# A change to a kernel

A Trainium2 kernel in Tile. Each change is traced through the code before it is run; then its result is given, and at the end why.

## The inputs

From the reference program:

~~~python
D_MODEL = 1024
BATCH = 1
SEQ = 1024
DEPTH = 1
EPS = 1e-6
GMLP_WIDTH = 768
GMLP_GROUPS = 4
GMLP_GROUP_DIM = GMLP_WIDTH // GMLP_GROUPS
GMLP_CHUNK = 128
HEAD_DIM = 64
HEADS_PER_GROUP = 4
DILATED_GROUPS = ((128, 1), (512, 4), (2048, 16))
N_ATTN_GROUPS = 3
N_ATTN_HEADS = N_ATTN_GROUPS * HEADS_PER_GROUP
ATTN_WIDTH = N_ATTN_HEADS * HEAD_DIM
ATTN_OUT_WIDTH = HEADS_PER_GROUP * HEAD_DIM
ATTN_BLOCK = 128
ROPE_THETA = 500000.0
ROT_DIM = HEAD_DIM // 4
N_BRANCHES = 2
IN_WIDTH = 2 * GMLP_WIDTH + 3 * ATTN_WIDTH + N_BRANCHES * D_MODEL
D_FF = 2816
CONV_WIDTH = 3
kernel_name = "hybrid_gmlp_dilated_attn_convffn"
_drawn_inputs = setup_inputs
def setup_inputs(seed: int = 0) -> dict:
    key = jax.random.key(seed)
    ks = jax.random.split(key, 16)
    f32 = jnp.float32
    nrm = lambda k, shape, scale: jax.random.normal(k, shape, f32) * scale
    return {
        "x": nrm(ks[0], (BATCH, SEQ, D_MODEL), 1.0),
        "positions": jnp.broadcast_to(jnp.arange(SEQ, dtype=jnp.int32), (BATCH, SEQ)),
        "mix_norm_g": 1.0 + nrm(ks[1], (DEPTH, D_MODEL), 0.02),
        "w_in": nrm(ks[2], (DEPTH, D_MODEL, IN_WIDTH), D_MODEL ** -0.5),
        "gmlp_norm_g": 1.0 + nrm(ks[3], (DEPTH, GMLP_WIDTH), 0.02),
        "w_spatial": nrm(ks[4], (DEPTH, GMLP_GROUPS, GMLP_CHUNK, GMLP_CHUNK), GMLP_CHUNK ** -0.5),
        "b_spatial": 1.0 + nrm(ks[5], (DEPTH, GMLP_GROUPS, GMLP_CHUNK), 0.1),
        "w_branch_a": nrm(ks[6], (DEPTH, GMLP_WIDTH, D_MODEL), GMLP_WIDTH ** -0.5),
        "w_branch_b": nrm(ks[7], (DEPTH, ATTN_OUT_WIDTH, D_MODEL), ATTN_OUT_WIDTH ** -0.5),
        "w_out": nrm(ks[8], (DEPTH, D_MODEL, D_MODEL), D_MODEL ** -0.5),
        "ffn_norm_g": 1.0 + nrm(ks[9], (DEPTH, D_MODEL), 0.02),
        "w_up": nrm(ks[10], (DEPTH, D_MODEL, 2 * D_FF), D_MODEL ** -0.5),
        "conv_w": nrm(ks[11], (DEPTH, CONV_WIDTH, D_FF), CONV_WIDTH ** -0.5),
        "conv_b": nrm(ks[12], (DEPTH, D_FF), 0.01),
        "w_down": nrm(ks[13], (DEPTH, D_FF, D_MODEL), D_FF ** -0.5),
        "final_norm_g": 1.0 + nrm(ks[14], (D_MODEL,), 0.02),
    }
def setup_inputs(seed=0):
    import zlib
    import numpy as np
    out = dict(_drawn_inputs(seed))
    spreads = {}
    factors = {'mix_norm_g': 4.562,
     'gmlp_norm_g': 8.0,
     'ffn_norm_g': 11.238,
     'conv_b': 31.624,
     'final_norm_g': 8.244}
    for name, (base, spread) in spreads.items():
        noise = np.random.default_rng([zlib.crc32(name.encode()), seed]).standard_normal(out[name].shape)
        drawn = base * np.exp(spread * noise) if base else spread * noise
        out[name] = __import__('jax').numpy.asarray(drawn.astype(out[name].dtype))
    for name, factor in factors.items():
        out[name] = (out[name] * factor).astype(out[name].dtype)
    return out
~~~

## The kernel

This version passes the check below. Parts that the changes do not touch are left out, as marked.

~~~python
from contextlib import ExitStack
from fractions import Fraction
import numpy as np
import concourse.bass as bass
import concourse.tile as tile
from concourse import mybir
from concourse._compat import with_exitstack
from concourse.masks import make_identity
F32 = mybir.dt.float32
F32R = mybir.dt.float32r
BF16 = mybir.dt.bfloat16
I32 = mybir.dt.int32
AF = mybir.ActivationFunctionType
ALU = mybir.AluOpType
PSUM = bass.MemoryType.PSUM
DRAM = bass.MemoryType.DRAM
P = 128
S = 1024
D = 1024
NB = S // P
KT = D // P
HALF = 512
GW = 768
NCT = GW // P
NH = 4
HD = 64
DFF = 2816
NFF = DFF // P
EPS = 1e-6
NEG = -1.0e30
ROT = 16
# ... lines 32 to 38 stand in the diff
    pi = Fraction(
        31415926535897932384626433832795028841971693993751058209749445923078164062862, 10**76
    )
    rest = 1 / (2 * pi)
    parts = []
    for i in range(n):
        unit = Fraction(1, 2 ** (14 + 12 * i))
        c = (rest / unit).__floor__()
        parts.append(float(c * unit))
        rest -= c * unit
    return parts
def input_pairs():
    def by_dim(off, g, dims):
        return [off + 256 * g + 64 * h + d for d in dims for h in range(NH)]
# ... lines 53 to 55 left out
    for p in range(3):
        pairs.append(("zv", p))
# ... lines 58 to 65 left out
    for dt in (0, 1, 2, 3, "zu", 4, 5, 6, 7):
        if dt == "zu":
            for p in range(3):
                pairs.append(("zu", p))
                cols += run(OFF_U + 256 * p, 256)
        else:
            pairs.append(("ga", dt))
# ... lines 73 to 75 left out
def block_kernel(
    ctx: ExitStack,
# ... lines 78 to 93 left out
):
# ... lines 95 to 101 left out
    const = ctx.enter_context(tc.tile_pool(name="const", bufs=1))
    small = ctx.enter_context(tc.tile_pool(name="small", bufs=4))
    r_stack, g0_stack = ExitStack(), ExitStack()
    rpool = r_stack.enter_context(tc.tile_pool(name="rpool", bufs=1, side="right"))
    g0pool = g0_stack.enter_context(
        tc.tile_pool(name="g0pool", bufs=1, side="right", reuse_waits="tile")
    )
    ps_acc = ctx.enter_context(tc.tile_pool(name="ps_acc", bufs=3, space=PSUM))
    ps_tr = ctx.enter_context(tc.tile_pool(name="ps_tr", bufs=2, space=PSUM))
    dram = ctx.enter_context(tc.tile_pool(name="dram", bufs=1, space=DRAM))
# ... lines 112 to 114 left out
    ident = const.tile([P, P], F32, name="ident")
    mhalf = const.tile([P, 1], F32, name="mhalf")
    chan = const.tile([P, 8 + NCT + 4 * NFF + KT], F32, name="chan")
    lower, upper = slice(0, HALF), slice(HALF, D)
    QK = KT // 2
    NK = NFF // 2
# ... lines 121 to 126 left out
    def tr_tile(name):
        return ps_tr.tile([P, HALF], F32, name=name, tag="tr")
# ... lines 129 to 134 left out
    def to_parts(hi, lo, src, lo_eng):
        nc.scalar.activation(hi, src, AF.Copy)
        fn = lambda: lo_eng.tensor_tensor(lo, src, f32(hi), ALU.subtract)
        if written[0] and lo_eng is nc.vector:
            waiting.append(fn)
# ... lines 140 to 142 left out
        for _ in range(min(n, len(waiting))):
            waiting.pop(0)()
    def write_order():
        stack = ExitStack()
        stack.enter_context(
# ... lines 148 to 151 left out
    def end_order(stack):
        low(len(waiting))
        written[0] = False
        stack.close()
    def rms_scale(name, src, width, junk):
        ms = small.tile([P, 1], F32, name=f"ms_{name}", tag="ms")
        nc.scalar.activation(junk, src, AF.Square, accum_out=ms)
        me = small.tile([P, 1], F32, name=f"me_{name}", tag="me")
        nc.gpsimd.tensor_scalar(me, ms, 1.0 / width, EPS, ALU.mult, ALU.add)
        rs = small.tile([P, 1], F32, name=f"rs_{name}", tag="rs")
        nc.gpsimd.tensor_tensor(rs, me, mhalf, ALU.pow)
        return rs
    def load_broadcast(dst, src):
        nc.sync.dma_start(dst, src.partition_broadcast(P).rearrange("q o d -> q (o d)"))
    clock = [0]
    pending = {}
    def after(lag, fn, first=False):
        due = pending.setdefault(clock[0] + lag, [])
        due.insert(0 if first else len(due), fn)
# ... lines 171 to 177 left out
    pe_order = ExitStack()
    pe_order.enter_context(tc.manual_schedule(engines={mybir.EngineType.PE}))
# ... lines 180 to 187 left out
    PAIRS, _ = input_pairs()
    NP_IN = len(PAIRS)
    w_stack, c_in, cx_stack, x_stack = ExitStack(), ExitStack(), ExitStack(), ExitStack()
    yc = w_stack.enter_context(tc.tile_pool(name="yc", bufs=1))
    wt = w_stack.enter_context(tc.tile_pool(name="wt", bufs=5))
    cpool = c_in.enter_context(tc.tile_pool(name="cpool", bufs=1))
    cxp = cx_stack.enter_context(tc.tile_pool(name="cxp", bufs=1))
    xp = x_stack.enter_context(tc.tile_pool(name="xp", bufs=1))
    ps_d_stack = ExitStack()
    ps_d = ps_d_stack.enter_context(tc.tile_pool(name="ps_d0", bufs=3, space=PSUM))
    YC = yc.tile([P, 2, 1024], F32, name="YC")
    X = xp.tile([P, 8, 1024], F32, name="X")
    C = [cpool.tile([P, 2, 1024], F32, name=f"C{i}") for i in range(2)]
    C.append(cxp.tile([P, 2, 1024], F32, name="C2"))
# ... lines 202 to 208 left out
    def in_load(n, which):
        st = wt.tile([P, KT, P], F32, name=f"wr_{n}_{which}", tag="wr")
        nc.sync.dma_start(st, w_in[2 * n + which])
        raws[n, which] = st
    def weight_sums(st_a, st_v, t3s, key, name, t3_tile, sum_eng):
        if name == "P6":
            b11, b12, b22 = (flat(x) for x in (st_a[:, :QK], st_v[:, :QK], st_v[:, QK:]))
            t3s[key] = t3_tile()
            sum_eng.tensor_tensor(t3s[key], b22, b12, ALU.subtract)
            nc.vector.tensor_tensor(b12, b12, b11, ALU.subtract)
            nc.vector.tensor_tensor(b11, b22, b12, ALU.subtract)
        elif name == "P4":
            b21, t2 = flat(st_a[:, QK:]), flat(st_a[:, :QK])
            sum_eng.tensor_tensor(b21, b21, t2, ALU.subtract)
    def weight_src(st_a, st_v, t3s, key, name):
        if name == "P7":
            return t3s.pop(key).rearrange("p (k c) -> p k c", k=QK)
        st = st_a if name in ("P1", "P2", "P6", "P4") else st_v
        return st[:, QK:] if name in ("P2", "P4", "P3") else st[:, :QK]
# ... lines 228 to 237 left out
    def in_split(n, name):
# ... lines 239 to 243 left out
        return (
            lambda: nc.scalar.activation(op[:, 0], src, AF.Copy),
            lambda: nc.vector.tensor_tensor(op[:, 1], src, f32(op[:, 0]), ALU.subtract),
# ... lines 247 to 254 left out
    in_order = [(FIRST, name) for name in ("P1", "P2", "P6", "P7", "P5", "P4")]
    in_order += [(FIRST + 1, "P1"), (FIRST, "P3")]
    in_order += [(FIRST + 1, name) for name in ("P2", "P6", "P7", "P5", "P4", "P3")]
    for n in range(FIRST + 2, NP_IN):
        in_order += [(n, name) for name in ("P1", "P6", "P2", "P7", "P5", "P4", "P3")]
    in_ready = {"load": 0, "op": 0}
    def in_ahead(i, far, look):
        while in_ready["load"] < min(i + far, len(in_order)):
            n, name = in_order[in_ready["load"]]
            if name == "P1" or name == "P6":
                in_load(n, int(name == "P6"))
            in_ready["load"] += 1
# ... lines 267 to 272 left out
    swap0 = wt.tile([P, S], F32, name="ones", tag="swap", bufs=1)
# ... lines 274 to 279 left out
    rows_of = [
        [C[2][:, 0], C[2][:, 1], YC[:, 0], YC[:, 1]], [C[1 + b // 2][:, b % 2] for b in range(4)]
# ... lines 282 to 289 left out
    def load_lead(kt, cs=slice(0, HALF)):
        nc.sync.dma_start(lead_w[kt][:, cs], w_lead[kt, :, cs])
    load_lead(0, slice(0, 256))
    load_x(0, (0,))
    load_lead(0, slice(256, HALF))
    pos = lent[:, 11 * NB * (ROT // 2) :][:, 0:NB].bitcast(I32)
# ... lines 296 to 306 left out
    make_identity(nc, ident)
    warm = acc_tile("warm")
    def warm_up(n):
        for _ in range(n):
            nc.tensor.matmul(warm[:, :P], ident, ident, start=True, stop=True)
    mss, rss = {}, {}
    gate = small.tile([P, 1], F32, name="gate", tag="gate", bufs=1)
    def square_row(h, b):
        if b == 0:
            mss[h] = small.tile([P, 4], F32, name=f"ms_x{h}", tag="ms4", bufs=2)
# ... lines 317 to 319 left out
    def root(h):
        me = small.tile([P, 4], F32, name=f"me_x{h}", tag="me4", bufs=2)
        rs = rss[h] = small.tile([P, 4], F32, name=f"rs_x{h}", tag="rs4", bufs=2)
        for cs in (slice(0, 3), slice(3, 4)):
            n = cs.stop - cs.start
            nc.gpsimd.tensor_scalar(me[:, cs], mss[h][:, cs], 1.0 / D, EPS, ALU.mult, ALU.add)
            nc.gpsimd.tensor_tensor(rs[:, cs], me[:, cs], mhalf.to_broadcast([P, n]), ALU.pow)
    dgs = [YC[:, i, upper] for i in range(2)]
    def diagonal(h):
        for b in range(4):
            dg, rs = dgs[h][:, b * P : (b + 1) * P], rss[h][:, b : b + 1]
            nc.vector.tensor_scalar(dg, ident, rs, (-1.0, 1.0)[h], ALU.mult, ALU.mult)
    def spread(h):
        bc = tr_tile(f"rs_bc{h}")
# ... lines 334 to 344 left out
    def in_left(name, k):
# ... lines 346 to 351 left out
        if name in NEGATED:
            return (
                lambda: nc.scalar.activation(hi, src, AF.Copy, scale=-1.0),
                lambda: nc.vector.scalar_tensor_tensor(
                    lo, src, -1.0, f32(hi), ALU.mult, ALU.subtract
                ),
            )
        return (
            lambda: nc.scalar.activation(hi, src, AF.Copy),
            lambda: nc.vector.tensor_tensor(lo, src, f32(hi), ALU.subtract),
# ... lines 362 to 370 left out
    def raw_left(h, kt, n=2):
# ... lines 372 to 377 left out
        return (
            lambda: nc.scalar.activation(hi, xs, AF.Copy),
            lambda: nc.vector.tensor_tensor(lo, xs, f32(hi), ALU.subtract),
        )
    def scale_x(h, kt, bc):
        xs = x_half(kt, h)
        nc.vector.scalar_tensor_tensor(xs, xs, chan[:, kt : kt + 1], bc, ALU.mult, ALU.mult)
# ... lines 385 to 398 left out
    def c_half(n, i, h):
        kind, g = PAIRS[n]
# ... lines 401 to 406 left out
    def in_turn(n, ap):
        kind, g = PAIRS[n]
# ... lines 409 to 411 left out
    FUNC = {"zv": AF.Gelu, "zu": AF.Gelu}
    LEFT = {"P1": "A11", "P2": "A12", "P6": "S2", "P7": "S3", "P5": "S1", "P4": "A22", "P3": "S4"}
    SHARED = {"P2": "P1", "P4": "P7", "P3": "P5"}
    in_banks = {}
    held = []
    def in_product(n, name):
# ... lines 418 to 420 left out
        elif name == "P1" or n >= 3:
# ... lines 422 to 426 left out
        for i, (w, a, kt) in enumerate(HIGH_FIRST):
# ... lines 428 to 435 left out
        if (n, name) == (FIRST, "P4"):
            held.append(lambda: in_evict(n, name, acc))
# ... lines 438 to 441 left out
    def in_evict(n, name, acc):
        kind, _ = PAIRS[n]
        func = FUNC.get(kind, AF.Copy)
        src = in_turn(n, acc)
        c11, c12, c21, c22 = (c_half(n, i, h) for h in range(2) for i in range(2))
        add = nc.vector.tensor_tensor
        def final(i, h, t):
            if func != AF.Copy:
                nc.scalar.activation(t, t, func)
            in_final(n, i, h)
        if name == "P1":
            nc.scalar.activation(c12, src, AF.Copy)
        elif name == "P6":
            add(c12, c12, src, ALU.add)
        elif name == "P2":
# ... lines 457 to 460 left out
        elif name == "P5":
# ... lines 462 to 471 left out
    def lead_op(kt, a, cs=slice(0, HALF)):
        arena, row = LEAD_ROWS[kt // QK]
        return two(arena, row + kt % QK)[:, a, cs]
    def lead_parts(kt, cs=slice(0, HALF)):
        hi, lo, src = lead_op(kt, 0, cs), lead_op(kt, 1, cs), lead_w[kt][:, cs]
        gain = chan[:, kt : kt + 1]
        return (
            lambda: nc.scalar.activation(hi, src, AF.Copy, scale=gain),
            lambda: nc.vector.scalar_tensor_tensor(
                lo, src, gain, f32(hi), ALU.mult, ALU.subtract
            ),
        )
    def lead_pass(b, kt, p, cs=slice(0, HALF)):
# ... lines 485 to 497 left out
    def lead_step(blocks, kt, cs=slice(0, HALF)):
        for p in range(3):
            for b in blocks:
# ... lines 501 to 503 left out
    def lead_final(b):
        h, c = divmod(b, 4)
        nc.scalar.activation(
            lead_value(b), lead_banks[b], AF.Gelu, scale=rss[h][:, c : c + 1]
        )
    mixd = dram.tile([NCT, P, S], F32, name="mixd")
    gated = dram.tile([2, KT, P, S], F32, name="gated")
    qkd = {(g, o): dram.tile([256, S], F32, name=f"{o}d{g}") for g in GROUPS for o in "qk"}
    zv = {}
    def in_final(n, i, h):
        kind, p = PAIRS[n]
        ct = c_tile(n)
        hs = slice(h * HALF, (h + 1) * HALF)
        if kind == "zv":
            if (i, h) in ((0, 1), (1, 0)):
                for bb in range(2):
                    after(5 + bb if h else 4 + bb, lambda b=4 * h + 2 * bb: turn_v(ct, b))
            if (i, h) == (1, 0):
                for b in range(NB):
                    after(7 + 2 * b, lambda b=b: norm_v(b))
                    after(12 + 2 * b, lambda b=b: spatial(b))
# ... lines 525 to 529 left out
        elif kind == "qc":
            if (i, h) == (1, 0):
                for t, o in enumerate("qk"):
# ... lines 533 to 536 left out
        elif kind == "ga":
            nc.sync.dma_start(gated[i, p, :, hs], ct[:, i, hs])
        else:
            c = 2 * p + i
            ys = ya[:, c, hs]
            nc.vector.tensor_tensor(ys, ys, ct[:, i, hs], ALU.mult)
    def turn_v(ct, b):
        pt = tr_tile(f"vt_{b}")
        for k in range(4):
            o = (b + k // 2) * P
            nc.tensor.transpose(pt[:, k * P : (k + 1) * P], ct[:, k % 2, o : o + P], ident)
        nc.scalar.activation(
            zv["V"][:, b : b + 2], pt.rearrange("p (b c) -> p b c", b=2), AF.Copy
        )
    ms_lead = small.tile([P, NB], F32, name="ms_lead", tag="ms8", bufs=1)
    def square_lead(bs):
        junk = tr_tile(f"sq_{bs[0]}")
# ... lines 554 to 558 left out
        nc.gpsimd.tensor_scalar(ms, ms, 1.0 / GW, EPS, ALU.mult, ALU.add)
    def norm_v(b):
        v = zv["V"][:, b]
        ms = small.tile([P, 1], F32, name=f"ms_v{b}", tag="ms")
        nc.scalar.activation(zv["junk"], v, AF.Square, accum_out=ms)
        me = small.tile([P, 1], F32, name=f"me_v{b}", tag="me")
        nc.gpsimd.tensor_scalar(me, ms, 1.0 / GW, None, ALU.mult)
        nc.gpsimd.tensor_tensor(me, me, ms_lead[:, b : b + 1], ALU.add)
        rs = small.tile([P, 1], F32, name=f"rs_v{b}", tag="rs")
        nc.gpsimd.tensor_tensor(rs, me, mhalf, ALU.pow)
        def scale():
            for t in (lead_value(b), v):
                nc.vector.tensor_scalar(t, t, rs, None, ALU.mult)
        after(2, scale)
    def spatial(b):
# ... lines 574 to 578 left out
        def place(c):
            k, i = where[c]
            os = slice(i * P, (i + 1) * P)
            return vs[k][:, os], pm[k][:, os]
        for c in order:
            k = where[c][0]
            if k not in pm:
                pm[k] = tr_tile(f"pm_{b}_{k}")
            v, acc = place(c)
            if c % 3 == 1:
                for s in range(2):
                    hs = slice(s * 64, s * 64 + 64)
                    nc.tensor.matmul(
                        acc[hs], v[:, hs], wspT[:, (c * 2 + s) // 3, :], start=True, stop=True
# ... lines 593 to 595 left out
        for c in order:
            v, acc = place(c)
            nc.vector.scalar_tensor_tensor(
                v, acc, chan[:, 8 + c : 9 + c], b_bc[:, c, :], ALU.mult, ALU.add
# ... lines 600 to 606 left out
    def open_zv():
        zp = zv["pool"]
        zv["V"] = zp.tile([P, NB, 256], F32, name="V")
# ... lines 610 to 613 left out
        for c in range(2 * NCT):
            g = c * 64 // 192
            nc.sync.dma_start(
                b_bc[(c % 2) * 64 : (c % 2) * 64 + 64, c // 2, :],
                b_spatial[0, g : g + 1, :].partition_broadcast(64).rearrange("q o t -> q (o t)"),
# ... lines 619 to 631 left out
    def turned(n):
        sw = wt.tile([P, S], F32, name=f"swap_{n}", tag="swap", bufs=1)
        t = c_tile(n)[:, 0]
        for r in (0, 64):
            nc.sync.dma_start(sw[r : r + 64], t[64 - r : 128 - r])
        def rope():
            _, g = PAIRS[n]
            for h in range(2):
                def part(ap):
                    hs = slice(h * HALF, (h + 1) * HALF)
                    if not g:
                        return ap[:, hs]
                    r = 4 if g == 1 else 8
                    return ap.rearrange("p (r b j) -> p b r j", r=r, b=2)[:, h]
                cos, sin = (in_turn(n, YC[:, i, h * HALF : (h + 1) * HALF]) for i in range(2))
                nc.vector.tensor_tensor(part(sw), part(sw), sin, ALU.mult)
                nc.vector.tensor_tensor(part(t), part(t), cos, ALU.mult)
                nc.vector.tensor_tensor(part(t), part(t), part(sw), ALU.add)
# ... lines 650 to 664 stand in the diff
            if self.has_prev:
                self.halves = sorted((T - 1, T), key=lambda t: t % KSLOTS)
            self.parts = (0, 1) if self.has_prev else (1,)
            self.blocks = [(h, s) for h in range(NH) for s in self.parts]
            self.name = f"{g}_{T}"
# ... lines 670 to 676 stand in the diff
                    nc.sync.dma_start(t[half * 64 : half * 64 + 64], src)
                got.append(t)
            self.q_raw, self.k_raw = got
        def turn(self):
            qs = self.qs = at.tile([P, NH, P], F32R, name=f"qs_{self.name}", tag="qs", bufs=1)
            nc.scalar.activation(qs, self.q_raw, AF.Copy)
            nc.vector.tensor_tensor(
                qs[64:P], self.q_raw[64:P], f32(qs[64:P]), ALU.subtract
            )
            to_parts(kring[:, self.slot, 0], kring[:, self.slot, 1], self.k_raw, nc.vector)
        def score(self):
            name = self.name
            sc = ps_x.tile([P, 2, 2, 256], F32, name=f"sc_{name}", tag="sc")
            s0, s1 = (t % KSLOTS for t in self.halves)
            for h in range(NH):
                dst = sc[:, h % 2, h // 2, :]
                if self.has_prev:
                    for part in range(2):
                        keys = kring[:, s0 : s1 + 1 : s1 - s0, part, h, :]
                        nc.tensor.matmul(
                            dst, self.qs[:, h, :], keys, start=part == 0, stop=part == 1
                        )
# ... lines 699 to 707 stand in the diff
                o = 0 if self.halves[0] < self.T else P
                mk = mask[:, o : o + 256]
            else:
                mk = mask[:, P : 2 * P]
            if not self.has_prev:
                nc.vector.tensor_tensor(
                    pr_t[:, :, 0:P].rearrange("p (b a) t -> p a b t", a=2), sc[:, :, :, P:256],
                    mk.unsqueeze(1).unsqueeze(1).to_broadcast([P, 2, 2, P]), ALU.add,
                )
            for h in range(NH):
                nc.vector.tensor_tensor_reduce(
                    out=pr_t[:, h, lo:256],
                    in0=sc[:, h % 2, h // 2, 0 : 256 - lo],
                    in1=mk if self.has_prev else pr_t[:, h, 0:P],
                    op0=ALU.add,
                    op1=ALU.max,
                    scale=1.0,
# ... lines 725 to 739 stand in the diff
                pp = tr_tile(f"pp_{self.name}_{q}")
                for i, (h, s) in enumerate(self.blocks[q : q + 4]):
                    nc.tensor.transpose(
                        pp[:, i * P : (i + 1) * P], self.pr[:, h, s * P : (s + 1) * P], ident
                    )
                dst = pT[:, q : q + 4, :]
                src = pp.rearrange("p (i t) -> p i t", i=4)
                if q == 0:
                    nc.scalar.activation(dst, src, AF.Copy)
                else:
# ... lines 750 to 821 stand in the diff
            after(s + 13, self.product)
    def attention(g, ct):
        vts = {}
        def turn_v(T):
            pt = tr_tile(f"avt_{g}_{T}")
            for k in range(4):
                o = (T + k // 2) * P
                nc.tensor.transpose(pt[:, k * P : (k + 1) * P], ct[:, k % 2, o : o + P], ident)
            vt = at.tile([P, 2, 256], F32, name=f"v_{g}_{T}", tag="vt", bufs=4)
            nc.scalar.activation(vt, pt.rearrange("p (t c) -> p t c", t=2), AF.Copy)
# ... lines 832 to 846 stand in the diff
        nc.gpsimd.memset(sign[:, 1::2], -1.0)
        for m in (mask[:, 0:P], mask[:, 2 * P : 3 * P]):
            nc.gpsimd.affine_select(
                out=m, in_=m, compare_op=ALU.is_ge, fill=NEG,
                base=0, pattern=[[1, P]], channel_multiplier=-1,
            )
        def causal(m):
            nc.gpsimd.affine_select(
                out=m, in_=m, compare_op=ALU.is_ge, fill=NEG,
                base=0, pattern=[[-1, P]], channel_multiplier=1,
            )
        def parity_mask():
            pg = tr_tile("pg")
            nc.tensor.matmul(pg[:, :P], sign, sign, start=True, stop=True)
            nc.vector.tensor_scalar(mask2, pg[:, :P], 1.0, -0.5 * NEG, ALU.subtract, ALU.mult)
            causal(mask2)
        causal(mask[:, P : 2 * P])
        after(8, parity_mask)
    wsum = {n: dram.tile([NK, P, HALF], F32, name=f"w{n}") for n in ("T1", "T2", "T3", "T4")}
    wd_raw = {}
    wd = ya = None
    def w_quarter(j, k, kt):
        return w_down_t[:, j * NK + kt, k * HALF : (k + 1) * HALF]
    def wd_load(kt):
        if kt < NK:
            for j in range(2):
                for k in range(2):
                    t = wd.tile([P, HALF], F32, name=f"wd{j}{k}_{kt}", tag=f"wd{j}{k}")
                    nc.sync.dma_start(t, w_quarter(j, k, kt))
                    wd_raw[kt, j, k] = t
    def wd_sums(kt):
# ... lines 878 to 880 left out
        for dst, a, b, op in (
            (b22, b22, b12, ALU.subtract), (b12, b12, b11, ALU.subtract),
            (b11, b22, b11, ALU.add), (b21, b21, b11, ALU.subtract),
# ... lines 884 to 887 left out
    def y_parts(h):
        hs = slice(h * HALF, (h + 1) * HALF)
        for c in range(8):
            t = two(R, 8 * h + c)
            to_parts(t[:, 0], t[:, 1], ya[:, c, hs] if c < NCT else YC[:, c - NCT, hs], nc.vector)
    wstaged, wunits, gates, merged = {}, {}, {}, {}
    def load_b(dt):
        st, cs = wstaged[dt], slice(dt * P, (dt + 1) * P)
        nc.sync.dma_start(st[:, 0:6, :], wa_t[:, :, cs])
        nc.sync.dma_start(st[:, 6:8, :], wb_t[:, :, cs])
# ... lines 898 to 901 left out
    def prep_b(dt):
        if dt < KT:
            his, los = [], []
            for hf in range(2):
                if dt < 2:
                    i = counts["in_op"]
                    counts["in_op"] += 1
                    arena, row = G1, 4 + i % OPS_IN
                else:
                    arena, row = WB_ROWS[dt][hf]
                op = arena[:, row, :].rearrange("p (a k c) -> p a k c", a=2, k=QK)
                hi, lo = op[:, 0], op[:, 1]
                to_parts(hi, lo, wstaged[dt][:, hf * 4 : hf * 4 + 4, :], nc.vector if dt < 2 else nc.gpsimd)
# ... lines 915 to 921 stand in the diff
    def rot_bank(name):
        if not rot_halves:
            t = ps_x.tile([P, 2, HALF], F32, name=name, tag="sc")
            rot_halves.extend((t[:, 1], t[:, 0]))
        return rot_halves.pop()
    def beginning():
        nc.scalar.dma_start(chan, per_channel)
        chain, wide, turns = rot_tables(
            nc, lent, [[YC[:, i, lower], YC[:, i, upper]] for i in range(2)],
            rot_bank, ident, pos, YC,
        )
        def some(n):
            for _ in range(min(n, len(chain))):
                chain.pop(0)()
        halves, first, then = (slice(0, 256), slice(256, HALF)), range(4), range(4, 8)
        nc.scalar.activation(gate, mhalf, AF.Gelu)
        warm_up(9)
        both(lead_parts(0, halves[0]), raw_left(0, 0, 1), lead_parts(0, halves[1]))
        for cs in halves:
            lead_step(first, 0, cs)
        for kt in range(1, QK):
            both(raw_left(0, kt, 1))
            both(lead_parts(kt))
            lead_step(first, kt)
# ... lines 946 to 950 left out
        lead_step(first, 4)
        lead_step(first, 5)
# ... lines 953 to 960 left out
        for p in range(3):
            if p == 1:
                bc0 = spread(0)
            for b in first:
# ... lines 965 to 967 left out
        for b in first:
# ... lines 969 to 989 left out
        for hi, _ in a11:
# ... lines 991 to 999 left out
        for _, lo in a11:
            lo()
        for hi, _ in a12:
# ... lines 1003 to 1007 left out
        for _, lo in a12:
# ... lines 1009 to 1011 left out
        square_lead(first)
# ... lines 1013 to 1018 left out
        in_product(FIRST, "P1")
# ... lines 1020 to 1028 left out
        for hi, _ in s3:
# ... lines 1030 to 1038 left out
    def meanwhile(i):
# ... lines 1040 to 1060 left out
        elif i == 3:
# ... lines 1062 to 1067 left out
            split_of(FIRST + 1, "P1")
            late[FIRST + 1, "P1"][0]()
        elif i == 4:
            late[FIRST + 1, "P1"][1]()
# ... lines 1072 to 1078 left out
            x_stack.close()
            zv["pool"] = zv_stack.enter_context(
                tc.tile_pool(name="zvp", bufs=1, reuse_waits="tile")
# ... lines 1082 to 1099 left out
        elif i == 13:
            for fn in wide[4:10]:
                fn()
        elif i == 14:
            for fn in wide[10:]:
                fn()
        elif i in (15, 16, 17, 18):
            turns.pop(0)()
    ordered = ExitStack()
    ordered.enter_context(
        tc.manual_schedule(engines={mybir.EngineType.DVE, mybir.EngineType.Activation})
    )
    some, steps_left, wide, turns, a22, s3 = beginning()
    for i, (n, name) in enumerate(in_order):
# ... lines 1114 to 1119 stand in the diff
        if i:
            in_product(n, name)
        if (n, name) == (FIRST + 1, "P5"):
            sums_ahead(i)
        meanwhile(i)
        if i == ORDERED:
            ordered.close()
        if n == 2 and name == "P3":
            ps_d_stack.close()
            ps_x = ps_x_stack.enter_context(
                tc.tile_pool(name="ps_x", bufs=1, space=PSUM, reuse_waits="tile")
            )
        if PAIRS[n] == ("v", GROUPS[0]) and name == "P6":
            while pending:
                tick()
            zv_stack.close()
            cx_stack.close()
            open_attention()
        if PAIRS[n] == ("ga", 3) and name == "P3":
# ... lines 1139 to 1147 stand in the diff
            wd_step += 1
        if n == NP_IN - 1 and name == "P1":
            for dt in range(2):
                wstaged[dt] = wt.tile([P, KT, P], F32, name=f"wbs_{dt}", tag="wr")
                load_b(dt)
        if n == NP_IN - 1 and name == "P6":
            y_parts(0)
        if n == NP_IN - 1 and name == "P7":
            y_parts(1)
    drain()
    prep_b(0)
    prep_b(1)
    ya_stack.close()
    c_in.close()
    w_stack.close()
    b_stack, wp_stack, c_stack = ExitStack(), ExitStack(), ExitStack()
    big = ctx.enter_context(tc.tile_pool(name="big", bufs=1, reuse_waits="tile"))
    Y = big.tile([P, 8, 1024], F32, name="Y")
    tp = b_stack.enter_context(tc.tile_pool(name="tp", bufs=4, reuse_waits="tile"))
    leadp = c_stack.enter_context(tc.tile_pool(name="leadp", bufs=1, reuse_waits="tile"))
    lead = leadp.tile([P, 3, 1024], F32R, name="lead", tag="lead")
    wp = wp_stack.enter_context(tc.tile_pool(name="wp", bufs=4, reuse_waits="tile"))
    ps_d = ctx.enter_context(tc.tile_pool(name="ps_d", bufs=3, space=PSUM, reuse_waits="tile"))
# ... lines 1171 to 1190 left out
    def chan_major(acc, unit, h, kts):
        for n, kt in enumerate(kts):
            for i, (a, b) in enumerate(PASSES):
# ... lines 1194 to 1204 left out
    osum = {n: dram.tile([P, QK, HALF], F32, name=f"o{n}") for n in ("T1", "T2", "T3", "T4")}
# ... lines 1206 to 1208 left out
    def wo_load(kt):
        for n, t in enumerate(wo_quarters(kt)):
            c = (n % 2) * HALF
            nc.sync.dma_start(t, w_out_t[:, (n // 2) * QK + kt, c : c + HALF])
    def wo_sums(kt):
        b11, b12, b21, b22 = wo_quarters(kt)
        for dst, a, b, op in (
            (b22, b22, b12, ALU.subtract), (b12, b12, b11, ALU.subtract),
            (b11, b22, b11, ALU.add), (b21, b21, b11, ALU.subtract),
# ... lines 1218 to 1227 left out
    def mix_sums(kt):
        a11, a12, a21, a22 = (mix_quarter(i, j, kt) for i in range(2) for j in range(2))
        tt, sub = nc.vector.tensor_tensor, ALU.subtract
        return (
            lambda: tt(a22, a21, a22, ALU.add),
            lambda: tt(a21, a11, a21, sub),
            lambda: tt(a11, a22, a11, sub),
            lambda: tt(a12, a12, a11, sub),
# ... lines 1236 to 1239 left out
    OSEQ = ("P1", "P2", "P6", "P5", "P3", "P7", "P4")
    B_OF = {"P1": "B11", "P2": "B21", "P6": "T2", "P7": "T3", "P5": "T1", "P4": "T4", "P3": "B22"}
    out_raw, out_ops = {}, {}
    out_done = {"load": 0, "op": 0}
    def out_load(q, st):
# ... lines 1245 to 1251 left out
        nc.sync.dma_start(st, src)
        out_raw[q] = st
# ... lines 1254 to 1272 left out
    def merge(dt, h, pa, pb):
        gt = gates[dt, h]
        nc.vector.tensor_tensor(gt[:, 0, :], gt[:, 0, :], pa, ALU.mult)
        nc.vector.tensor_tensor(gt[:, 1, :], gt[:, 1, :], pb, ALU.mult)
# ... lines 1277 to 1304 left out
    for q in range(2):
        st = wp.tile([P, 8, P], F32, name=f"wos_{q}", tag="wbs", bufs=2)
        out_load(q, st.rearrange("p (k a) c -> p k (a c)", k=2))
# ... lines 1308 to 1353 left out
    wp_stack.close()
    wq = c_stack.enter_context(tc.tile_pool(name="wq", bufs=4, reuse_waits="tile"))
# ... lines 1356 to 1360 left out
    x1d = dram.tile([S, D], F32, name="x1d")
    gd = dram.tile([NFF, P, S], F32, name="gd")
    gsum = {n: dram.tile([NK, P, HALF], F32, name=f"g{n}") for n in ("S1", "S2", "S3")}
# ... lines 1364 to 1367 left out
    def up_load(ff, which):
        st = wq.tile([P, KT, P], F32, name=f"up_{which}_{ff}", tag="upst", bufs=5)
        nc.sync.dma_start(st, w_up[which * NFF + ff])
        upst[ff, which] = st
# ... lines 1372 to 1375 left out
    order = [(ff, name) for name in ("P1", "P2") for ff in LEADS]
    order += [(ff, name) for ff in LEADS[:2] for name in ("P6", "P7", "P5", "P4", "P3")]
    for ff in range(3, NFF):
        ahead = [(ff + 1, "P1"), (ff + 1, "P2")] if ff < NFF - 1 else []
        order += [(ff, "P6"), *ahead[:1], (ff, "P7"), (ff, "P5"), *ahead[1:], (ff, "P4"), (ff, "P3")]
    last_p2 = order.index((NFF - 1, "P2"))
# ... lines 1382 to 1389 left out
    def up_op(ff, name):
        if name == "P5":
# ... lines 1392 to 1396 left out
        lo_eng = nc.vector if name in ("P2", "P5", "P4") or (ff in LEADS and name == "P1") else free
# ... lines 1398 to 1402 left out
    ready = {"load": 0, "op": 0}
    def up_ahead(loads, opened):
        while ready["load"] < min(loads, len(order)):
            ff, name = order[ready["load"]]
            if name in ("P1", "P6"):
                up_load(ff, int(name == "P6"))
            ready["load"] += 1
# ... lines 1410 to 1417 left out
    def turn_h(b, bank):
        xn = xns.pop(b)
        for c in range(2):
            pt = bank(f"ht_{b}_{c}")
            for k in range(4):
                nc.tensor.transpose(
                    pt[:, k * P : (k + 1) * P], xn[c][:, k * P : (k + 1) * P], ident
# ... lines 1425 to 1427 left out
            nc.vector.tensor_tensor(
                dst.rearrange("p (k t) -> p k t", k=4),
                pt.rearrange("p (k t) -> p k t", k=4),
                gain.unsqueeze(2).to_broadcast([P, 4, P]),
                ALU.mult,
# ... lines 1433 to 1436 left out
    def out_ahead(loads, opened):
        while out_done["load"] < min(loads, 14):
            q = out_done["load"]
            if q >= 2:
                st = wq.tile([P, KT, P], F32, name=f"wos_{q}", tag="upst", bufs=5)
                out_load(q, st.rearrange("p (k a) c -> p k (a c)", k=2))
            out_done["load"] += 1
# ... lines 1444 to 1471 left out
    def out_result(name, blk, acc):
        q11, q12, q21, q22 = quarters(blk)
        tt = nc.vector.tensor_tensor
# ... lines 1475 to 1662 left out
        add = nc.vector.tensor_tensor
# ... lines 1664 to 1693 left out
    steps = [(j, kt) for j in range(7) for kt in range(NK)]
# ... lines 1695 to 1702 left out
    def down_load(s):
# ... lines 1704 to 1706 left out
        got = []
# ... lines 1708 to 1731 left out
    def sums_h(b):
        tt, sub = nc.vector.tensor_tensor, ALU.subtract
# ... lines 1734 to 1741 left out
    def beginning_up():
        tt = nc.vector.tensor_tensor
# ... lines 1744 to 1850 left out
    for i, (ff, name) in enumerate(order):
# ... lines 1852 to 1877 left out
        if i == last_p2:
            g0_stack.close()
            dr = dr_stack.enter_context(
                tc.tile_pool(name="dr", bufs=16, side="right", reuse_waits="tile")
# ... lines 1882 to 1951 left out
    def down_done(name, blk, acc):
        q11, q12 = Y[:, blk, lower], Y[:, blk, upper]
        q21, q22 = Y[:, 4 + blk, lower], Y[:, 4 + blk, upper]
        tt = nc.vector.tensor_tensor
# ... lines 1956 to 1985 left out
    for j, name in enumerate(SEQ):
# ... lines 1987 to 1992 left out
        for kt in range(together):
# ... lines 1994 to 1996 left out
            if s == 3:
# ... lines 1998 to 2001 left out
                dp = ctx.enter_context(tc.tile_pool(name="dp", bufs=2, reuse_waits="tile"))
# ... lines 2003 to 2024 left out
    before = EPS
# ... lines 2026 to 2029 left out
        before = me[:, i : i + 1]
# ... lines 2031 to 2033 left out
def rot_tables(nc, lent, wides, bank, ident, pos, out):
    NF = ROT // 2
    W = NB * NF
    ang, sn, cs = (lent[:, i * W : (i + 1) * W] for i in range(3))
    both, pr, s, n = (lent[:, (3 + 2 * i) * W : (5 + 2 * i) * W] for i in range(4))
# ... lines 2039 to 2044 left out
    steps, spreads = [], []
# ... lines 2046 to 2061 left out
    def halves():
# ... lines 2063 to 2080 left out
        nc.scalar.activation(cs, s0, AF.Sin, scale=two_pi)
    steps.append(sines)
    def widen(i, c, rep):
        nc.scalar.activation(
# ... lines 2085 to 2088 left out
            scale=-1.0 if i == 1 and rep < 2 else 1.0,
# ... lines 2090 to 2094 left out
    def turn(i, c):
        pt = bank(f"rot_{i}_{c}")
# ... lines 2097 to 2122 left out
def kernel(**inputs):
# ... lines 2124 to 2128 left out
    for name in _INS:
        a = np.ascontiguousarray(laid[name])
        arrays[f"in_{name}_dram"] = a
        args.append(
            nc.dram_tensor(
# ... lines 2134 to 2136 left out
    for i, (shape, dtype) in enumerate(_OUTS):
        dt = mybir.dt.from_np(np.dtype(dtype))
        args.append(nc.dram_tensor(f"out_{i}_dram", shape, dt, kind="ExternalOutput").ap())
# ... lines 2140 to 2143 left out
~~~

## The check

Each version is built for the chip and then run in the instruction-level simulator with its race detector on. The run must end, and the outputs must be finite and agree with the reference within bounds. A version can fail by a data race, a semaphore race, a deadlock, NaN or inf, wrong values, a read of memory that it has not written, or a refusal by the build. The simulator fills memory that was never written with NaN and refuses most reads of bytes that still belong to an earlier tile. Tile gives a tile its slot at its first write; tiles of one tag take their slots in the order in which the code first writes them, while other ready work may be reordered; a deadlock over slots is found when the kernel is built.

## Change 1, to the kernel above

~~~diff
--- before.py
+++ after.py
@@ -32,7 +32,7 @@
 OFF_U, OFF_V, OFF_Q, OFF_K, OFF_VV, OFF_G = 0, 768, 1536, 2304, 3072, 3840
 GROUPS = (1, 2, 0)
 FIRST = 2
-UW = NH * HD + 2 * NH
+SW = 2 * NH
 KSLOTS = 2
 INV_FREQ = [float(np.float32(500000.0 ** (-i / ROT))) for i in range(0, ROT, 2)]
 def inv_two_pi_parts(n):
@@ -650,15 +650,19 @@
             for r, o, d0 in ((0, "q", 0), (32, "k", 0), (64, "q", 32), (96, "k", 32)):
                 nc.sync.dma_start(qkd[g, o][d0 : d0 + 32, :], t[r : r + 32])
         after(12, rope)
-    scratch = {g: dram.tile([S, UW], F32, name=f"scr{g}") for g in (1, 2)}
+    scratch = {g: dram.tile([S, SW], F32, name=f"scr{g}") for g in (1, 2)}
+    summed_d = {g: dram.tile([256, S], F32, name=f"od{g}") for g in (1, 2)}
+    share_d = dram.tile([3 * NH, S], F32, name="share")
+    def by_channel(t):
+        return t.rearrange("(c p) s -> p c s", p=P)
     def scratch_rows(g, T):
         if g == 1:
             r, bb = T // 2, T % 2
             return scratch[1][bb * HALF + r : (bb + 1) * HALF : 4, :]
         return scratch[2][T::8, :]
     class Attend:
-        def __init__(self, g, T, vts):
-            self.g, self.T, self.vts = g, T, vts
+        def __init__(self, g, T, vts, out):
+            self.g, self.T, self.vts, self.out = g, T, vts, out
             self.has_prev = (g == 0 and T > 0) or (g == 1 and T % 2 == 1)
             self.slot = T % KSLOTS
             self.halves = [T, T]
@@ -670,7 +674,7 @@
         def load(self):
             got = []
             for o in "qk":
-                t = at.tile([P, NH, P], F32, name=f"{o}_{self.name}", tag="qk", bufs=3)
+                t = at.tile([P, NH, P], F32, name=f"{o}_{self.name}", tag="qk", bufs=2)
                 src = qkd[self.g, o][:, self.T * P : (self.T + 1) * P]
                 src = src.rearrange("(d h) t -> d h t", h=NH)
                 for half in range(2):
@@ -699,9 +703,12 @@
                 else:
                     nc.tensor.matmul(dst, self.qs[:, h, :], kring[:, s0, :, h, :], start=True, stop=True)
             lo = 0 if self.has_prev else P
-            st = at.tile([P, UW], F32, name=f"st_{name}", tag="st", bufs=2)
+            if self.g:
+                st = at.tile([P, SW], F32, name=f"st_{name}", tag="st", bufs=2)
+            else:
+                st = stats[:, 0, self.T, :]
             mx = small.tile([P, NH], F32, name=f"mx_{name}", tag="mx")
-            pr_t = at.tile([P, NH, 256], F32, name=f"pr_{name}", tag="pr", bufs=2)
+            pr_t = at.tile([P, NH, 256], F32, name=f"pr_{name}", tag="pr", bufs=1)
             if self.g == 2:
                 mk = mask2
             elif self.has_prev:
@@ -725,15 +732,16 @@
                     scalar=-3.0e38,
                     accum_out=mx[:, h : h + 1],
                 )
-            nm = st[:, 256 : 256 + NH]
-            den = st[:, 256 + NH : 256 + 2 * NH]
+            nm, den = st[:, 0:NH], st[:, NH:SW]
             nc.vector.tensor_scalar(nm, mx, -0.125, None, ALU.mult)
             for h in range(NH):
                 nc.scalar.activation(
                     pr_t[:, h, lo:256], pr_t[:, h, lo:256], AF.Exp,
                     bias=nm[:, h : h + 1], scale=0.125, accum_out=den[:, h : h + 1],
                 )
-            self.st, self.pr = st, pr_t
+            if self.g:
+                nc.sync.dma_start(scratch_rows(self.g, self.T), st)
+            self.pr = pr_t
         def turn_p(self):
             pT = at.tile([P, NH * 2, P], F32, name=f"pT_{self.name}", tag="pT", bufs=1)
             for q in range(0, len(self.blocks), 4):
@@ -750,72 +758,33 @@
                     nc.vector.tensor_copy(dst, src)
             self.pT = pT
         def product(self):
-            pu = ps_x.tile([P, 256], F32, name=f"pu_{self.name}", tag="pu")
+            pu = ps_x.tile([P, 2, P], F32, name=f"pu_{self.name}", tag="pu")
             n = len(self.parts)
-            for i, (h, s) in enumerate(self.blocks):
-                vt = self.vts[self.halves[s]]
-                nc.tensor.matmul(
-                    pu[:, h * HD : (h + 1) * HD],
-                    self.pT[:, i, :],
-                    vt[:, h * HD : (h + 1) * HD],
-                    start=i % n == 0,
-                    stop=i % n == n - 1,
-                )
-            if self.g != 0:
-                nc.vector.tensor_copy(self.st[:, 0:256], pu)
-                nc.sync.dma_start(scratch_rows(self.g, self.T), self.st)
-            else:
-                self.combine(pu)
-        def combine(self, pu):
-            T, st = self.T, self.st
-            others = []
-            for g in (1, 2):
-                t = at.tile([P, UW], F32, name=f"ld_{g}_{T}", tag=f"ld{g}", bufs=1)
-                nc.sync.dma_start(t, scratch[g][T * P : (T + 1) * P, :])
-                others.append(t)
-            srcs = [st] + others
-            nms = [t[:, 256 : 256 + NH] for t in srcs]
-            dens = [t[:, 256 + NH : 256 + 2 * NH] for t in srcs]
-            w = small.tile([P, 3, NH], F32, name=f"w_{T}", tag="w", bufs=2)
-            nmin = small.tile([P, NH], F32, name=f"nmin_{T}", tag="nmin", bufs=2)
-            z = small.tile([P, NH], F32, name=f"z_{T}", tag="z", bufs=2)
-            wd = small.tile([P, 3, NH], F32, name=f"wd_{T}", tag="wd", bufs=2)
-            nc.vector.tensor_tensor(nmin, nms[1], nms[2], ALU.min)
-            nc.vector.tensor_tensor(nmin, nmin, nms[0], ALU.min)
-            for g in range(3):
-                nc.vector.tensor_tensor(w[:, g, :], nmin, nms[g], ALU.subtract)
-            nc.scalar.activation(w, w, AF.Exp)
-            for g in range(3):
-                nc.vector.tensor_tensor(wd[:, g, :], w[:, g, :], dens[g], ALU.mult)
-            nc.vector.tensor_tensor(z, wd[:, 0, :], wd[:, 1, :], ALU.add)
-            nc.vector.tensor_tensor(z, z, wd[:, 2, :], ALU.add)
-            nc.vector.reciprocal(z, z)
-            zb = z.unsqueeze(1).to_broadcast([P, 3, NH])
-            nc.vector.tensor_tensor(w, w, zb, ALU.mult)
-            def v4(ap):
-                return ap.rearrange("p (h d) -> p h d", h=NH)
-            def wb(g):
-                return w[:, g, :].unsqueeze(2).to_broadcast([P, NH, HD])
-            yb = st[:, 0:256]
-            nc.vector.tensor_tensor(v4(yb), v4(pu), wb(0), ALU.mult)
-            for g in (1, 2):
-                o = others[g - 1]
-                nc.gpsimd.tensor_tensor(v4(o[:, 0:256]), v4(o[:, 0:256]), wb(g), ALU.mult)
-                nc.gpsimd.tensor_tensor(yb, yb, o[:, 0:256], ALU.add)
-            after(5, self.turn_y, first=True)
-        def turn_y(self):
-            pt = tr_tile(f"ybt_{self.T}")
-            for c in range(2):
-                nc.tensor.transpose(
-                    pt[:, c * P : (c + 1) * P], self.st[:, c * P : (c + 1) * P], ident
-                )
-            nc.scalar.activation(
-                YC[:, :, self.T * P : (self.T + 1) * P],
-                pt[:, 0:256].rearrange("p (c t) -> p c t", c=2),
-                AF.Copy,
-            )
+            for pair in range(2):
+                for k, s in enumerate(self.parts):
+                    vt = self.vts[self.halves[s]]
+                    for h in (2 * pair, 2 * pair + 1):
+                        r = h % 2 * HD
+                        nc.tensor.matmul(
+                            pu[r : r + HD, pair, :],
+                            vt[:, h * HD : (h + 1) * HD],
+                            self.pT[:, h * n + k, :],
+                            start=k == 0,
+                            stop=k == n - 1,
+                        )
+            nc.scalar.activation(self.columns(), pu, AF.Copy)
+            if self.T == NB - 1 and self.g:
+                nc.sync.dma_start(by_channel(summed_d[self.g]), self.out)
+        def columns(self):
+            T = self.T
+            if self.g == 0:
+                return self.out[:, :, T * P : (T + 1) * P]
+            if self.g == 1:
+                r, bb = T // 2, T % 2
+                return self.out[:, :, bb * HALF + r : (bb + 1) * HALF : 4]
+            return self.out[:, :, T::8]
         def start(self, s):
-            after(max(1, s - 6), self.load)
+            after(max(1, s - 4), self.load)
             after(s, self.turn)
             after(s + 3, self.score)
             after(s + 8, self.turn_p)
@@ -832,15 +801,84 @@
             vts[T], vts[T + 1] = vt[:, 0], vt[:, 1]
         for T, lag in zip(range(0, 8, 2), (5, 7, 10, 12)):
             after(lag, lambda T=T: turn_v(T), first=True)
+        out = at.tile([P, 2, S], F32, name=f"o_{g}", tag="o", bufs=1) if g else YC
         for T in range(8):
-            Attend(g, T, vts).start(4 + 5 * T)
-    at = kring = mask = mask2 = None
+            Attend(g, T, vts, out).start(4 + 5 * T)
+        if not g:
+            after(30, load_stats)
+            after(45, weigh)
+            after(47, turn_share, first=True)
+    def load_stats():
+        for g in (1, 2):
+            nc.sync.dma_start(stats[:, g], scratch[g].rearrange("(t p) c -> p t c", p=P))
+    share = {}
+    def weigh():
+        work = at.tile([P, 2, 256], F32, name="share", tag="vt", bufs=4)
+        W = 3 * NB * NH
+        w, wd, nmin, z = (
+            work[:, i, a : a + n]
+            for i, a, n in ((0, 0, W), (0, W, W), (0, 2 * W, NB * NH), (0, 2 * W + NB * NH, NB * NH))
+        )
+        share["w"], share["t"] = w, work[0:W, 1, 0:P]
+        by_g = w.rearrange("p (g h t) -> p g t h", g=3, h=NH)
+        wd = wd.rearrange("p (g h t) -> p g t h", g=3, h=NH)
+        nmin, z = (ap.rearrange("p (h t) -> p t h", h=NH) for ap in (nmin, z))
+        nms, dens = stats[:, :, :, 0:NH], stats[:, :, :, NH:SW]
+        tt = nc.vector.tensor_tensor
+        tt(nmin, nms[:, 1], nms[:, 2], ALU.min)
+        tt(nmin, nmin, nms[:, 0], ALU.min)
+        for g in range(3):
+            tt(by_g[:, g], nmin, nms[:, g], ALU.subtract)
+        nc.scalar.activation(w, w, AF.Exp)
+        for g in range(3):
+            tt(wd[:, g], by_g[:, g], dens[:, g], ALU.mult)
+        tt(z, wd[:, 0], wd[:, 1], ALU.add)
+        tt(z, z, wd[:, 2], ALU.add)
+        nc.vector.reciprocal(z, z)
+        for g in range(3):
+            tt(by_g[:, g], by_g[:, g], z, ALU.mult)
+    def turn_share():
+        pt = tr_tile("share_t")
+        n = 3 * NB * NH
+        nc.tensor.transpose(pt[0:n, 0:P], share["w"], ident)
+        nc.scalar.activation(share["t"], pt[0:n, 0:P], AF.Copy)
+        nc.sync.dma_start(share_d.rearrange("c (t q) -> (c t) q", q=P), share["t"])
+    def mix_groups(pool):
+        shares = share_d.rearrange("(g c r) s -> g r c s", g=3, r=2)
+        tt = nc.vector.tensor_tensor
+        got = {}
+        def load(h, g):
+            hs = slice(h * HALF, (h + 1) * HALF)
+            wb = pool.tile([P, 2, HALF], F32, name=f"wb_{h}_{g}", tag="wb", bufs=2)
+            for r in range(2):
+                nc.sync.dma_start(wb[r * HD : (r + 1) * HD], shares[g, r, :, hs].partition_broadcast(HD))
+            o = YC[:, :, hs]
+            if g:
+                o = pool.tile([P, 2, HALF], F32, name=f"ob_{h}_{g}", tag="ob", bufs=2)
+                nc.sync.dma_start(o, by_channel(summed_d[g])[:, :, hs])
+            got[h, g] = wb, o
+        def scale(h, g):
+            wb, o = got[h, g]
+            (nc.gpsimd if g else nc.vector).tensor_tensor(o, o, wb, ALU.mult)
+        def add(h, g):
+            tt(got[h, 0][1], got[h, 0][1], got[h, g][1], ALU.add)
+        steps = [(h, g) for h in range(2) for g in range(3)]
+        load(*steps[0])
+        load(*steps[1])
+        for i, (h, g) in enumerate(steps):
+            after(3 + 3 * i, lambda h=h, g=g: scale(h, g))
+            if g:
+                after(6 + 3 * i, lambda h=h, g=g: add(h, g))
+            if i + 2 < len(steps):
+                after(4 + 3 * i, lambda i=i: load(*steps[i + 2]))
+    at = kring = mask = mask2 = stats = None
     def open_attention():
-        nonlocal at, kring, mask, mask2
+        nonlocal at, kring, mask, mask2, stats
         at = at_stack.enter_context(tc.tile_pool(name="at", bufs=2, reuse_waits="tile"))
         kring = at.tile([P, KSLOTS, 2, NH, P], F32R, name="kring", bufs=1)
         mask = at.tile([P, 3 * P], F32, name="mask", bufs=1)
         mask2 = at.tile([P, P], F32, name="mask2", bufs=1)
+        stats = at.tile([P, 3, NB, SW], F32, name="stats", bufs=1)
         sign = at.tile([P, 2, 256], F32, name="sign", tag="vt", bufs=4)[0:1, 0, 0:P]
         nc.gpsimd.memset(mask, 0.0)
         nc.gpsimd.memset(sign[:, 0::2], 1.0)
@@ -915,7 +953,7 @@
                 his.append(hi)
                 los.append(lo)
             wunits[dt] = (his, los)
-    at_stack, zv_stack, ya_stack = ExitStack(), ExitStack(), ExitStack()
+    at_stack, zv_stack, ya_stack, comb_stack = (ExitStack() for _ in range(4))
     ps_x_stack = ExitStack()
     wd_step = 0
     rot_halves = []
@@ -1114,6 +1152,9 @@
         in_ahead(i, 9, 4 if i > 7 else 0)
         if (n, name) != (FIRST + 1, "P5"):
             sums_ahead(i)
+        if PAIRS[n] == ("zu", 2) and name == "P1":
+            comb_stack.close()
+            wd = ya_stack.enter_context(tc.tile_pool(name="wd", bufs=2, reuse_waits="tile"))
         if PAIRS[n][0] == "zu" and name == "P1":
             for c in range(2 * PAIRS[n][1], 2 * PAIRS[n][1] + 2):
                 nc.sync.dma_start(ya[:, c, :], mixd[c])
@@ -1139,9 +1180,11 @@
             drain()
             at_stack.close()
             ps_x_stack.close()
-            wd = ya_stack.enter_context(tc.tile_pool(name="wd", bufs=2, reuse_waits="tile"))
             yap = ya_stack.enter_context(tc.tile_pool(name="yap", bufs=1, reuse_waits="tile"))
             ya = yap.tile([P, NCT, S], F32, name="ya")
+            mix_groups(
+                comb_stack.enter_context(tc.tile_pool(name="comb", bufs=2, reuse_waits="tile"))
+            )
         if wd is not None and name in ("P1", "P5"):
             wd_sums(wd_step - 1)
             wd_load(wd_step)
~~~

### Trace

1. Hunks in order.
 - `UW` becomes `SW = 8`.
 - `scratch` narrows to [1024, 8]; DRAM tiles `summed_d` and `share_d` appear; `Attend` takes `out`.
 - Tag `qk` goes from 3 to 2 buffers, and `pr` from 2 to 1.
 - Group 0 statistics go into `stats[:, 0, T, :]`; the others go into `st` and by DMA to `scratch`.
 - `product` swaps its operands, writes `pu` [P, 2, P] by channel, and ACT copies it to `self.columns()`. `combine` and `turn_y` go.
 - `load` moves from s-6 to s-4.
 - `load_stats`, `weigh`, `turn_share`, `mix_groups`, `stats` and tag `o` are new.
 - `comb_stack` is new. It opens after ga 3 P3 and closes at zu 2 P1, and the `wd` pool now opens there.

2. Space in `at`. `qk` gives back 2048 bytes, `pr` 4096, two `st` about 2048, and `ld1` plus `ld2` 2112: about 10304. Added are `o` at 8192 and `stats` at 3*8*8*4 = 768, so 8960. The pool shrinks. `comb` holds 2*4096 + 2*4096 = 16384 bytes; `wd` holds 4 tags * 2 * 2048 = 16384 and takes its place later. Pools nest as yap, then comb closed, then wd. Space does not grow.

3. Can `pr` with one buffer deadlock? T=0 has s=4: score at 7, turn_p at 12. T=1 has s=9: score at 12. Both fall in tick 12, and `start(T)` appended turn_p(0) before `start(T+1)` appended score(1). The reader precedes the next writer. For T=7, score is at 42, the tick of turn_p(6), again behind it. `qk`: turn(0) at 4, load(1) at max(1, 5) = 5, so both old tiles have their readers before the new writes. This closes.

4. Does `product` keep its accumulation groups apart? For pair 0 with two parts, the order is k=0 h=0, k=0 h=1, k=1 h=0, k=1 h=1. h=0 writes partitions 0-63 and h=1 writes 64-127. The Trainium skill's PSUM page limits a first_mm clear to the bank and the quadrants written, so h=1's start leaves h=0's bits. Pair 1 starts in the same bank only after pair 0 has finished, and data is not cleared. The index `h * n + k` matches `blocks`. Output row r+d of pair is channel 64h+d, the layout `turn_y` gave YC. It holds.

5. Columns. Group 1, T=7: r=3, bb=1, columns 515:1024:4, 128 of them. Group 2: T::8 gives 128. Eight T cover all 1024 columns before the DMA at T=7. Tag `o` has one buffer: the old `kring` order already needs group 2's turn(0), at a+4, behind group 1's score(7), at b+42. So product at a+17 comes after b+52, and the first tile's DMA is emitted before the second tile's first write.

6. `weigh` at 45 follows score(7) at 42 and load_stats at 30. W = 96, and the pieces are 0-96, 96-192, 192-224 and 224-256 of 256. The `vt` slot it takes was last read by product(2) at 27. `turn_share` transposes [128, 96] to [96, 128]; row (g h t) lands at share row g*4+h, columns t*128+q. `mix_groups` reads h = 2c+r on partitions 64r..., which agrees with the channels. The weights are exp(nmin - nm)/z, the old formula.

7. `mix_groups` slots. `ob` tiles load at the call, 4, 10 and 13; the adds freeing the first two are at 9 and 12. `wb` loads at 4, 7, 10 and 13 follow scales at 3, 6, 9 and 12. The last add is at tick 21. comb closes 15 products later. The body of `tick` in `in_product` is left out, but a product likely ticks at least twice. About 28 ticks cover 21.

8. What else hangs on `wd`? The loop line is `if wd is not None and name in ("P1", "P5"):` followed by `wd_sums(wd_step - 1)`, `wd_load(wd_step)` and `wd_step += 1`. NK = NFF // 2 = 22 // 2 = 11. `wd_load` handles one kt, and `wd_sums` comes one step behind it, so steps 0 to 11, twelve in all, are needed to form sums for kt 0 to 10.
 - Before: `wd` existed from ga 3 P3. P3 is not in the tuple, so steps began at zu 0 P1: zu 0, 1, 2 and ga 4, 5, 6, 7, seven pairs, two steps each, 14. Enough.
 - After: `wd` exists from zu 2 P1. Pairs zu 2, ga 4, 5, 6, 7: five pairs, 10 steps. First: step 0 does sums(-1), load(0). Middle: step 5 does sums(4), load(5). Last, ga 7 P5: step 9 does sums(8), load(9).

9. Could the order hold more pairs? `for dt in (0, 1, 2, 3, "zu", 4, 5, 6, 7)` ends the list. IN_WIDTH is 5888, which is 23 pairs of 256: 3 zv, 9 attention, 8 ga, 3 zu. All are counted. Could the rest be made up after the loop? The printed lines there run `drain()`, `prep_b(0)`, `prep_b(1)`, `ya_stack.close()`; no wd step appears, and the diff adds none.

10. Consequence. `wsum` tiles are DRAM [NK, P, HALF] for T1 to T4. Slices kt = 9 and 10 of each receive no write; kt 9 is loaded and never summed, kt 10 is not even loaded. The down phase walks `steps = [(j, kt) for j in range(7) for kt in range(NK)]`, kt up to 10. The body of `down_load` is left out, but the products using T1 to T4 have no other printed source. DRAM never written holds the simulator's NaN, so what these products load is NaN.

11. Ranking. The attention rework traces clean. The delayed `wd` pool leaves two of eleven weight-sum slices unwritten on every schedule. It should show as NaN coming from the fill; a report as a read of unwritten memory is the nearer alternative.

Verdict before the run: it produces NaN or inf (chance of passing: 6 in 100).

### Result

The version produced NaN or inf.

~~~text
NonfiniteError: wT2_160 has 65536 nan elements, 100%
~~~

## Trying a fix

Steps 8 to 10 found it. `wT2_160` is the DRAM tile `wsum["T2"]`, and 65536 = 128 * 512 elements, 100% NaN, is one `kt` slice. A repair needs twelve steps in five pairs; a third step per pair gives fifteen and keeps the delayed pool.

~~~diff
--- before.py
+++ after.py
@@ -1186,5 +1186,5 @@
                 comb_stack.enter_context(tc.tile_pool(name="comb", bufs=2, reuse_waits="tile"))
             )
-        if wd is not None and name in ("P1", "P5"):
+        if wd is not None and name in ("P1", "P2", "P5"):
             wd_sums(wd_step - 1)
             wd_load(wd_step)
~~~

Step 11, at ga 6 P5, now forms the sums of kt 10, where it also fell before the change. Each tag's two buffers still serve one load and the sums one step behind. Three surplus steps reach `wd_sums(13)`; the old count already reached 12, so the left-out guard likely covers it. Space is unchanged. The main risk is a fault in the new attention code that this NaN hid. Chance of passing: 88 in 100.

The patched version passed the check.

The run confirms that the count of steps was the whole fault, in the simulator; the patched version was not run on a chip. The patch cures it: all eleven slices are now summed and stored. The three surplus steps rested on a guess at the left-out guards of `wd_sums`, which the pass bears out. Nothing of the change is given up. Opening `wd` earlier would also mend it, but `comb` holds that space until zu 2.

## Why change 1 failed

The deciding rule comes from the check, which fills memory that was never written with NaN: DRAM must be written before it is read. The passing kernel kept that rule by opening `wd` after ga 3, which left seven pairs and 14 steps. A chip would be harmed too, since the down products would take whatever those bytes hold (not run).

The trace in hindsight. The forecast was right, and step 8 decided it. One figure is false. Step 7: "comb closes 15 products later" should be 14, because zu 0 and zu 1 run seven each and `comb_stack.close()` comes before `in_product` of zu 2 P1; its own 28 ticks match 14. Step 7 also rested on left-out tick lines, and step 10 on the left-out body of `down_load`; the message settles the latter for `wT2`. That the attention rework is sound is supported by the patched version passing with it unchanged.

To carry over. When a change opens a pool later and a loop is gated on that pool, count the loop's remaining trips against the number of slices it must load and sum, including the step by which the sums lag the loads.
